# A change to a kernel

A Trainium2 kernel in Tile for eight cores. Each change is traced through the code before it is run; then its result is given, and at the end why.

## The inputs

From the reference program:

~~~python
D_MODEL = 2048
BATCH = 1
SEQ = 256
DEPTH = 2
N_EVEN = (DEPTH + 1) // 2
N_ODD = DEPTH // 2
NORM_EPS = 1e-6
NEG_INF = -1e30
FORCE_SCORE = 1e30
TINY = 1e-30
D_A = D_MODEL
A_DK = 128
A_HEADS = D_A // 128
A_DV = D_A // A_HEADS
A_QK = A_HEADS * A_DK
A_CHUNK = 64
D_B = D_MODEL
B_HEADS = 16
B_DH = D_B // B_HEADS
B_KV = 4
B_HPG = B_HEADS // B_KV
B_KVW = B_KV * B_DH
CMP_LEN = 32
CMP_STRIDE = 16
SEL_LEN = 64
SEL_TOPK = 16
WIN = 512
WIN_QB = 128
SEL_QB = 32
D_RNN = 2560
RG_BLOCKS = 10
RG_BS = D_RNN // RG_BLOCKS
CONV_W = 4
RG_C = 8.0
EVEN_SIZES = (A_QK, A_QK, D_A, D_A, D_B, B_KVW, B_KVW, B_KVW, B_KVW, B_KVW, B_KVW, 3 * B_HEADS, D_B)
EVEN_IN = sum(EVEN_SIZES)
EVEN_SPLIT_AT = tuple(int(v) for v in np.cumsum(EVEN_SIZES)[:-1])
EVEN_MIX = D_A + D_B
kernel_name = "hybrid_hgrn2_nsa_rglru_trunk"
_first_inputs = setup_float32
_narrow_inputs = setup_float32
~~~

The reference program's inputs, by name, type and shape, before any split over the cores:

~~~text
x: bfloat16 [1, 256, 2048]
norm_w: bfloat16 [2, 2048]
final_norm_w: bfloat16 [2048]
even_w_in: bfloat16 [1, 2048, 15408]
even_w_out: bfloat16 [1, 4096, 2048]
hgrn_lb_logits: bfloat16 [1, 2048]
hgrn_norm_w: bfloat16 [1, 2048]
cmp_pe_k: bfloat16 [1, 32, 128]
cmp_w1_k: bfloat16 [1, 4096, 128]
cmp_w2_k: bfloat16 [1, 128, 128]
cmp_pe_v: bfloat16 [1, 32, 128]
cmp_w1_v: bfloat16 [1, 4096, 128]
cmp_w2_v: bfloat16 [1, 128, 128]
odd_w_in: bfloat16 [1, 2048, 5120]
odd_w_out: bfloat16 [1, 2560, 2048]
rg_conv_w: bfloat16 [1, 4, 2560]
rg_conv_b: bfloat16 [1, 2560]
rg_w_a: bfloat16 [1, 10, 256, 256]
rg_b_a: bfloat16 [1, 2560]
rg_w_i: bfloat16 [1, 10, 256, 256]
rg_b_i: bfloat16 [1, 2560]
rg_lambda: bfloat16 [1, 2560]
~~~

## The kernel

This version passes the check below. Parts that the changes do not touch are left out, as marked.

~~~python
import contextlib
import ml_dtypes
import numpy as np
import concourse.bass as bass
from concourse import mybir
BF = mybir.dt.bfloat16
F32 = mybir.dt.float32
AF = mybir.ActivationFunctionType
ALU = mybir.AluOpType
AX = mybir.AxisListType
EPS = 1e-6
TINY = 1e-30
NEG = -1e30
SCALE = 128 ** -0.5
NC_ = 8
ALL8 = ("core_a", "core_b", "hbm")
GROUPS = [list(range(8))]
LEVELS = (1, 2, 4, 8, 16)
def input_shard_spec():
    return {
        "even_w_out": (None, None, ALL8),
        "odd_w_out": (None, None, ALL8),
        "cmp_w1_k": (None, ALL8, None),
        "cmp_w1_v": (None, ALL8, None),
        "cmp_pe_k": (None, ALL8, None),
        "cmp_pe_v": (None, ALL8, None),
        "hgrn_norm_w": (None, ALL8),
        "final_norm_w": (ALL8,),
    }
def _bf(a):
    return np.asarray(a, dtype=np.float32).astype(ml_dtypes.bfloat16)
# ... lines 32 to 52 left out
def kernel(tc, ins, outs):
# ... lines 54 to 56 left out
    V, S, G, T = nc.vector, nc.scalar, nc.gpsimd, nc.tensor
# ... lines 58 to 62 left out
    w_in1 = ins["odd_w_in"]
    quad = pid // 4
    lane = pid % 4
    grp = pid // 2
    with contextlib.ExitStack() as es:
        pool = es.enter_context(tc.tile_pool(name="main", bufs=1))
        psum = es.enter_context(tc.tile_pool(name="psum", bufs=8, space=bass.MemoryType.PSUM))
        SLOT = {
            "wi": "g3", "wg": "wf", "wbg": "wq", "wo0a": "wnq", "wo0b": "wf", "wo1": "wkv",
            "gate6": "xs", "w1sb": "gb", "gate2": "gb", "w1xc": "gc", "gate7": "gc", "mt": "xs", "gate5": "wnq", "w1xa": "xs",  "w1g": "g3", "gate1": "g1", "gate3": "g3", "gate4": "wkv",
            "yo0": "wnq", "yo1": "wf", "junka": "kd", "sgm": "sg", "fs": "sbg", "dg0": "KV", "rb0": "rb0",
            "thg0": "dm0", "thg1": "dm1", "thg2": "PT0", "z": "qself", "dg": "kself", "rb1": "K2_16", "m1": "A",
        }
        l1 = ["a0", "a1", "a2", "hh0", "hh1", "hh2", "tg0", "tg1", "tg2", "gg0", "gg1", "gg2", "x1t", "x2", "sq0", "sq1"]
        l0 = ["Q2_1", "K2_1", "Q2_2", "K2_2", "Q2_4", "K2_4", "f", "kd", "qd", "Q2_8", "K2_8", "Q2_16", "sg", "sbg", "KV", "cb"]
        SLOT.update(zip(l1, l0))
        def sb(name, shape, dt=BF):
            return pool.tile(shape, dt, name=name, tag=SLOT.get(name, name))
        def bank(dt=F32):
            return psum.tile([128, 512 if dt == F32 else 1024], dt, name="ps", tag="ps")
# ... lines 83 to 87 left out
        YW = 258
# ... lines 89 to 101 left out
        def gather(dst, src, **pat):
            s = free_sems.pop(0)
            d = dst if isinstance(dst, bass.AP) else dst[:]
            sr = src if isinstance(src, bass.AP) else src[:]
            inc = cc.remote_dma_broadcast_einops(d, sr, remote_sem=s, **(pat or {"repeat": "R p f -> S p R f"}))
            cc.wait_inc(s, inc, acquire=[d])
# ... lines 108 to 113 left out
        def warm(n):
            ps = psum.tile([128, 512], F32, name="ps", tag="ps")
            for i in range(n):
                T.matmul(ps[:, 0:128], onesr[:, 0:128], onesr[:, 0:128], start=True, stop=True)
# ... lines 118 to 125 left out
        def wslice(w, col, n):
            return w[0, :, bass.ds(col, n)].rearrange("(k p) c -> p k c", p=128)
        def load2(dst, src, n=4, pieces=None):
            k = dst.shape[1] // n
            for i in pieces or range(n):
                nc.sync.dma_start(out=dst[:, i * k:(i + 1) * k, 0:src.shape[2]], in_=src[:, i * k:(i + 1) * k, :])
# ... lines 132 to 139 left out
        prma = sb("prma", [16, 128])
        ch_o = (pid + quad) * 256
        ch_s = quad * 1024 + 1024 + pid * 64
        nc.scalar.dma_start(out=cst[:, 0:128], in_=bfc_d[:, 0:128])
        nc.scalar.dma_start(out=prma[0:16, :], in_=ins["norm_w"][0, :].rearrange("(k p) -> k p", p=128))
        nc.scalar.dma_start(out=cst[:, 128:], in_=bfc_d[:, 128:])
        nc.gpsimd.dma_start(out=lam_[:, 0:2], in_=ins["rg_lambda"][0, bass.ds(ch_o, 256)].rearrange("(k p) -> p k", p=128))
        nc.gpsimd.dma_start(out=lam_[0:64, 2:3], in_=ins["rg_lambda"][0, bass.ds(ch_s, 64)].rearrange("(k p) -> p k", p=64))
        ident = cst[:, 0:128]
        tri = cst[:, 128:256]
        m6 = cst[:, 256:448].rearrange("p (l t) -> p l t", l=6)
        blk = cst[:, 448:576].rearrange("p (j t) -> p j t", j=4)
        cneg = cst[:, 576:606].rearrange("p (t n) -> p t n", t=2)
        def load_out(dst, half):
            load2(dst, ins["even_w_out"][0, half * 2048:(half + 1) * 2048, :].rearrange("(k p) c -> p k c", p=128))
        wq = sb("wq", [128, 16, 256])
        wf = sb("wf", [128, 16, 262])
        wnq = sb("wnq", [128, 16, 256])
        load2(wkv, wslice(w_in0, 10240 + pid * 384, 384), pieces=[1, 2, 3])
        al = sb("al", [128, 260])
        nc.sync.dma_start(out=al[:], in_=al_d[bass.ds(pid, 1), :, :].rearrange("o p c -> p (o c)"))
        slope = al[:, 256:260].bitcast(F32)
        load2(wf, wslice(w_in0, 2048 + pid * 256, 256), n=2)
# ... lines 163 to 174 left out
        def prow(r, n, src):
            nc.gpsimd.dma_start(out=prm[r:r + n, :], in_=src)
        def prow_sh(r, n, src):
            nc.gpsimd.dma_start(out=prm[r:r + n, 0:64], in_=src)
        prow(R_PE, 4, ins["cmp_pe_k"][0])
        prow(R_PE + 4, 4, ins["cmp_pe_v"][0])
        prow(R_GAIN, 2, ins["hgrn_norm_w"][0].rearrange("(k p) -> k p", p=128))
        prow(R_NW1, 2, ins["norm_w"][1, bass.ds(pid * 256, 256)].rearrange("(k p) -> k p", p=128))
        for j in range(4):
            prow(R_CW + 2 * j, 2, ins["rg_conv_w"][0, j, bass.ds(ch_o, 256)].rearrange("(k p) -> k p", p=128))
        prow_sh(R_SH, 4, ins["rg_conv_w"][0, :, bass.ds(ch_s, 64)])
        prow(R_CB, 2, ins["rg_conv_b"][0, bass.ds(ch_o, 256)].rearrange("(k p) -> k p", p=128))
        prow_sh(R_SH + 4, 1, ins["rg_conv_b"][0:1, bass.ds(ch_s, 64)])
        for m in LEVELS:
            G.memset(Q2[m][:], 0.0)
# ... lines 190 to 192 left out
        A = sb("A", [128, 4, 128])
# ... lines 194 to 197 left out
        dum = sb("dum", [128, 2], F32)
        S.activation(dum[:, 0:1], onesf[:, 0:1], AF.Sqrt)
        sm = sb("sm", [128, 4, 3], F32)
        V.memset(sm[:], 1.0)
# ... lines 202 to 211 left out
        def acc(ps, c, w, w0, m, rhs, ks, first, last):
            for k in ks:
                T.matmul(ps[0:m, c:c + 256], w[:, k, w0:w0 + m], rhs(k), start=(first and k == ks[0]), stop=(last and k == ks[-1]))
        ALLK = list(range(16))
        h0 = lambda k: hT[:, k, :]
        kps = [bank() for _ in range(3)]
        def kv_part(q4, js=(0, 1, 2)):
            for j in js:
                acc(kps[j], 0, wkv, j * 128, 128, h0, ALLK[q4 * 4:(q4 + 1) * 4], q4 == 0, q4 == 3)
        for hf in range(2):
            if hf == 1:
                kv_part(0)
            for t in range(2):
                S.activation(junka[:], xs[:, t, hf * 1024:(hf + 1) * 1024], AF.Square, scale=2048 ** -0.5, accum_out=ssp[:, t, hf:hf + 1])
                for g in (2 * hf, 2 * hf + 1):
                    ps = bank(BF)
# ... lines 228 to 237 left out
        V.tensor_tensor(ss0[:], ssp[:, :, 0], ssp[:, :, 1], op=ALU.add)
        S.activation(ss0[:], ss0[:], AF.Sqrt, bias=epst[:, 0:1])
        V.reciprocal(r0[:], ss0[:])
        std = sb("std", [128, 2], F32)
# ... lines 242 to 244 left out
        def row_diag(name, r):
            rb = sb(name + "_b", [128, 2])
            rl = sb(name + "_l", [128, 2], F32)
            d = sb(name, [128, 2, 2, 128])
            V.tensor_copy(rb[:], r)
            for t in range(2):
                V.tensor_scalar(d[:, 0, t, :], ident, r[:, t:t + 1], None, op0=ALU.mult)
            V.tensor_tensor(rl[:], r, rb[:], op=ALU.subtract)
            for t in range(2):
                V.tensor_scalar(d[:, 1, t, :], ident, rl[:, t:t + 1], None, op0=ALU.mult)
            return d
        def row_bcast(ps, d):
            for i in range(2):
                T.matmul(ps[:, 0:256], onesr[:, 0:128], d[:, i, :, :].rearrange("p t c -> p (t c)"), start=(i == 0), stop=(i == 1))
# ... lines 259 to 263 left out
        V.scalar_tensor_tensor(lt[:], lam_[:], -1.0, lam_[:], op0=ALU.mult, op1=ALU.max)
        S.activation(lt[:], lt[:], AF.Exp, scale=-1.0)
        S.activation(lt[:], lt[:], AF.Ln, bias=1.0)
        S.activation(dum[:, 0:1], onesf[:, 0:1], AF.Sigmoid)
        def rstd_of(name, ssum, n, inv):
            ms = sb(name + "_ms", [128, n], F32)
            r = sb(name, [128, n], F32)
            G.tensor_scalar(ms[:], ssum, inv, EPS, op0=ALU.mult, op1=ALU.add)
            G.tensor_tensor(r[:], ms[:], mhalf[:, 0:n], op=ALU.pow)
            return r
        def proj_cm(ps, c, w, w0, m, rhs):
            acc(ps, c, w, w0, m, rhs, ALLK, True, True)
        def both(w):
            ps = bank()
            for h in range(2):
                proj_cm(ps, h * 256, w, h * 128, 128, h0)
            return ps
        def two(ap):
            return ap.rearrange("p (h t) -> p h t", h=2)
# ... lines 283 to 301 left out
        for g, n in enumerate(["rg_b_a", "rg_b_i"]):
            nc.gpsimd.dma_start(out=prb[2 * g:2 * g + 2, :], in_=ins[n][0, bass.ds(ch_o, 256)].rearrange("(k p) -> k p", p=128))
            nc.gpsimd.dma_start(out=prb[4 + g:5 + g, 0:64], in_=ins[n][0:1, bass.ds(ch_s, 64)])
        V.tensor_scalar(cng[:], lam_[:], -1.0, 0.0, op0=ALU.mult, op1=ALU.max)
        V.tensor_tensor(lt[:], lt[:], cng[:], op=ALU.add)
# ... lines 307 to 316 left out
        S.activation(fs[:], f[:], AF.Sigmoid)
        S.activation(kd[:], f[:], AF.Sigmoid, scale=-1.0)
        S.activation(dum[:, 0:1], onesf[:, 0:1], AF.Exp)
        wg = sb("wg", [128, 16, 256])
# ... lines 321 to 327 left out
        E = {1: f[:]}
# ... lines 329 to 333 left out
        for m in (32, 64, 128):
            Q2[m] = sb(f"Q2_{m}", [128, 512 // (2 * m), m])
            K2[m] = sb(f"K2_{m}", [128, 512 // (2 * m), m])
        def level(m, x, X2, half):
            nb = 512 // (2 * m)
            v = lambda tl: tl.rearrange("p (b two m) -> p b two m", two=2, m=m)
            xh = v(x[:])[:, :, half, :]
            dst = v(X2[m][:])[:, :, half, :] if m <= 16 else X2[m][:]
            if half == 0:
                G.tensor_copy(dst, xh)
            else:
                S.activation(dst, xh, AF.Copy)
            if m < 128:
                e = E[m].rearrange("p (b two) -> p b two", two=2)
                V.tensor_tensor(xh, xh, e[:, :, 1 - half:2 - half].to_broadcast([128, nb, m]), op=ALU.mult)
        level(1, kd, K2, 0)
        sgm = sb("sgm", [128, 512], F32)
        ps = both(wq)
        V.tensor_tensor(two(qd[:]), two(ps[:, 0:512]), rb0b, op=ALU.mult)
        S.activation(sgm[:], qd[:], AF.Tanh, scale=0.5)
        level(2, kd, K2, 0)
        V.scalar_tensor_tensor(qd[:], sgm[:], 1.0, qd[:], op0=ALU.add, op1=ALU.mult)
# ... lines 356 to 362 left out
        xo = sb("xo", [128, 2, 256])
        nc.sync.dma_start(out=xo[:], in_=ins["x"][0, :, bass.ds(pid * 256, 256)].rearrange("(t p) c -> p t c", p=128))
        level(8, kd, K2, 0)
        qT = sb("qT", [128, 2, 256])
# ... lines 367 to 377 left out
        def i_evac(t):
            S.activation(vh[:, t, :], ips[t][:, 0:256], AF.Copy, scale=r0h[:, t:t + 1])
            S.activation(gt[:, t, :], ips[t][:, 256:262], AF.Tanh, scale=r0h[:, t:t + 1])
        level(1, sgm, Q2, 1)
        level(16, kd, K2, 0)
# ... lines 383 to 387 left out
        KV = sb("KV", [128, 4, 256])
        for i in (1, 3, 0, 2):
            V.tensor_copy(KV[:, i, :], kvflat[:, bass.ds((8 + 4 * i + grp) * 256, 256)])
        pc = sb("pc", [128, 34], F32)
        V.tensor_copy(pc[:], prps[:, 0:34])
# ... lines 393 to 399 left out
        for s in range(2):
            for g in range(4):
                seg = kvflat[:, bass.ds(pid * 4 + (s * 4 + g) * 256, 228)]
                win = seg.rearrange("p (n x) -> p n x", x=4)
                G.tensor_tensor(
# ... lines 405 to 424 left out
        def score_mm(h, t):
            n = (t + 1) * 128
            qs = qT[:, h, t * 128:(t + 1) * 128]
            sps = bank()
            for b in range(2):
                reg = sps[:, b * 256:b * 256 + n]
                T.matmul(reg, qs, KV[:, 2 * b, 0:n], start=True, stop=True)
            score_ps[h, t] = sps
        def score(h, t):
            i = h * 2 + t
            n = (t + 1) * 128
            sps = score_ps[h, t]
            for b in range(2):
                reg = sps[:, b * 256:b * 256 + n]
                V.tensor_tensor_reduce(reg, reg, mt[:, h, t * 128:t * 128 + n], 1.0, -3e38, ALU.add, ALU.max, mx[:, i, b + 1:b + 2])
            V.tensor_scalar(nm[:, i, 1:3], mx[:, i, 1:3], -SCALE, None, op0=ALU.mult)
            pe_ = sb(f"pe{i}", [128, 2, 256])
            for b in range(2):
                S.activation(pe_[:, b, 0:n], sps[:, b * 256:b * 256 + n], AF.Exp, scale=SCALE, bias=nm[:, i, b + 1:b + 2], accum_out=sm[:, i, b + 1:b + 2])
            pex.append(pe_)
        def cmp_mm():
            ps = bank()
            for s in range(2):
                for l in range(4):
                    T.matmul(ps[:, s * 60:(s + 1) * 60], w1[s][:, l, :], cb[:, s, :, l], start=(l == 0), stop=(l == 3))
            return ps
        def cmp_send(ps):
            pm = sb("pm", [128, 8, 30], F32)
            pmv = pm[:].rearrange("p (g b) (s n) -> p g b s n", b=2, s=2)
            for s in range(2):
                S.activation(pmv[:, :, :, s, :], ps[:, s * 60:(s + 1) * 60].rearrange("p (g n) -> p g n", g=4).unsqueeze(2).to_broadcast([128, 4, 2, 15]), AF.Copy, scale=gate5[:, 0:1])
            gather(pall, pm, rearrange="R P S F -> S P R F")
        sg = sb("sg", [128, 2, 256], F32)
        gps_ = []
        def gate_mm(t):
            gps_.append(bank())
            for k in range(16):
                T.matmul(gps_[t][:, 0:256], hT[:, k, t * 128:(t + 1) * 128], wg[:, k, :], start=(k == 0), stop=(k == 15))
        def gate_act(t):
            S.activation(sg[:, t, :], gps_[t][:, 0:256], AF.Tanh, scale=r0h[:, t:t + 1])
        def gate_mul(t):
            V.scalar_tensor_tensor(sg[:, t, :], sg[:, t, :], 1.0, gps_[t][:, 0:256], op0=ALU.add, op1=ALU.mult)
# ... lines 467 to 484 left out
        def att_sum(h):
            dps = att_ps[h][0]
            dm = sb(f"dm{h}", [128, 2, 6, 32])
            V.tensor_tensor(dm[:], dps[:, 0:384].rearrange("p (s l t) -> p s l t", s=2, l=6), m6.unsqueeze(1).to_broadcast([128, 2, 6, 32]), op=ALU.mult)
            V.tensor_tensor(dm[:, :, 0:3, :], dm[:, :, 0:3, :], dm[:, :, 3:6, :], op=ALU.add)
            att_dm[h] = dm
        def att_place(h):
            dm = att_dm[h]
            yield V.tensor_tensor(dm[:, :, 0, :], dm[:, :, 0, :], dm[:, :, 1, :], op=ALU.add)
            for j in range(4):
                r = slice(j * 32, (j + 1) * 32)
                yield V.tensor_tensor(A[r, h * 2:h * 2 + 2, r], dm[r, :, 0, :], dm[r, :, 2, :], op=ALU.add)
        def att_copy(h):
            bps = att_ps[h][1]
            S.copy(A2[:, h, :], bps[:, 0:128])
            for j in range(2):
                S.copy(A[j * 64:j * 64 + 32, h * 2:h * 2 + 2, j * 64 + 32:j * 64 + 64], bps[j * 64:j * 64 + 32, 256:320].rearrange("p (s t) -> p s t", s=2))
            S.copy(A[0:64, h * 2:h * 2 + 2, 64:128], bps[0:64, 128:256].rearrange("p (s t) -> p s t", s=2))
        def weights():
            V.tensor_scalar(gt[:], gt[:], 0.5, 0.5, op0=ALU.mult, op1=ALU.add)
            V.reciprocal(cf[:, :, 1:3], sm[:, :, 1:3])
            c = cf[:, :, 1:3].rearrange("p (h t) b -> p h t b", h=2)
            V.tensor_tensor(c, c, gt[:].rearrange("p t (h c) -> p h t c", h=2)[:, :, :, 1:3], op=ALU.mult)
        def weigh(h, t, pool_side=False):
            n = (t + 1) * 128
            if pool_side:
                p_ = pex[h * 2 + t][:, :, 0:n]
                G.tensor_tensor(p_, p_, cf[:, h * 2 + t, 1:3].unsqueeze(2).to_broadcast([128, 2, n]), op=ALU.mult)
            else:
                for b in range(2):
                    p_ = pex[h * 2 + t][:, b, 0:n]
                    V.tensor_scalar(p_, p_, cf[:, h * 2 + t, b + 1:b + 2], None, op0=ALU.mult)
# ... lines 517 to 520 left out
        def cmp_sum():
            V.tensor_reduce(hid[:].rearrange("p s n -> p (s n)"), pall[:].rearrange("p r n -> p n r"), axis=AX.X, op=ALU.add)
            S.activation(hs[:], hid[:], AF.Tanh, scale=0.5)
        def cmp_hidden():
            V.scalar_tensor_tensor(hb[:], hs[:], 1.0, hid[:], op0=ALU.add, op1=ALU.mult)
        def cmp_out_mm():
            ps = bank()
            T.matmul(ps[:, 0:15], w2[0][:], hb[:, 0, :], start=True, stop=True)
            T.matmul(ps[0:15, 128:256], hb[:, 1, :], w2[1][:], start=True, stop=True)
            return ps
        def cmp_out_evac(ps):
            V.tensor_scalar(kcT[:], ps[:, 0:15], 0.5, None, op0=ALU.mult)
            V.tensor_scalar(vc[0:15, :], ps[0:15, 128:256], 0.5, None, op0=ALU.mult)
# ... lines 534 to 536 left out
        def cmp_score_mm():
            cps = bank()
            for h in range(2):
                for t in range(2):
                    i = h * 2 + t
                    T.matmul(cps[:, i * 16:i * 16 + 15], qT[:, h, t * 128:(t + 1) * 128], kcT[:], start=True, stop=True)
            return cps
        def cmp_softmax(cps, other):
            next(other)
            V.tensor_tensor(csc[:], cps[:, 0:64].rearrange("p (i n) -> p i n", n=16)[:, :, 0:15], ct[:, :, 0:15], op=ALU.add)
            next(other)
            V.tensor_reduce(mx[:, :, 0:1], csc[:], axis=AX.X, op=ALU.max)
            next(other)
            V.tensor_scalar(nm[:, :, 0:1], mx[:, :, 0:1], -SCALE, 1e27, op0=ALU.mult, op1=ALU.min)
            list(other)
            for i in range(4):
                S.activation(pcx[:, i, :], csc[:, i, :], AF.Exp, scale=SCALE, bias=nm[:, i, 0:1], accum_out=sm[:, i, 0:1])
        def cmp_weigh():
            V.tensor_scalar(sm[:, :, 0:1], sm[:, :, 0:1], 1e-20, None, op0=ALU.max)
            yield V.reciprocal(cf[:, :, 0:1], sm[:, :, 0:1])
            c = cf[:, :, 0:1].rearrange("p (h t) o -> p h t o", h=2)
            V.tensor_tensor(c, c, gt[:].rearrange("p t (h c) -> p h t c", h=2)[:, :, :, 0:1], op=ALU.mult)
            V.tensor_tensor(pcb[:], pcx[:], cf[:, :, 0:1].to_broadcast([128, 4, 15]), op=ALU.mult)
        def cmp_pT():
            tps = bank(BF)
            for i in range(4):
                T.transpose(tps[0:15, i * 128:(i + 1) * 128], pcb[:, i, :], ident)
            V.tensor_copy(PTc[0:15, :], tps[0:15, 0:512])
        PTs = {}
        pt_ps = {}
        def prob_t(h):
            P0, P1 = pex[2 * h], pex[2 * h + 1]
            tps = pt_ps[h] = bank(BF)
            for b in range(2):
                T.transpose(tps[:, b * 384:b * 384 + 128], P0[:, b, 0:128], ident)
                T.transpose(tps[:, b * 384 + 128:b * 384 + 256], P1[:, b, 0:128], ident)
                T.transpose(tps[:, b * 384 + 256:b * 384 + 384], P1[:, b, 128:256], ident)
        def prob_evac(h):
            PT = PTs[h] = sb(f"PT{h}", [128, 2, 384])
            S.activation(PT[:].rearrange("p b n -> p (b n)"), pt_ps[h][:, 0:768], AF.Copy)
# ... lines 577 to 582 left out
        def av_mm(h):
            ops_[h] = o_ = bank()
            vs = lambda s: vh[:, s, h * 128:(h + 1) * 128]
            T.matmul(o_[:, 128:256], A2[:, h, :], vs(0), start=True, stop=False)
            T.matmul(o_[:, 128:256], A[:, h * 2 + 1, :], vs(1), start=False, stop=True)
            T.matmul(o_[:, 0:128], A[:, h * 2, :], vs(0), start=True, stop=True)
        ro = {}
        def o_norm(h):
            for t in range(2):
                S.activation(ojk[:], ops_[h][:, t * 128:(t + 1) * 128], AF.Square, scale=std[:, t:t + 1], accum_out=oss[:, h * 2 + t:h * 2 + t + 1])
        def o_rstd(h):
            ms = sb(f"oms{h}", [128, 2], F32)
            ro[h] = r = sb(f"ro{h}", [128, 2], F32)
            G.tensor_tensor(ms[:], oss[:, 2 * h:2 * h + 2], eps0[:], op=ALU.add)
            G.tensor_tensor(r[:], ms[:], mhalf[:, 0:2], op=ALU.pow)
        def yt_(h):
            for t in range(2):
                V.scalar_tensor_tensor(yt[:, t * 2 + h, :], ops_[h][:, t * 128:(t + 1) * 128], ro[h][:, t:t + 1], sg[:, t, h * 128:(h + 1) * 128], op0=ALU.mult, op1=ALU.mult)
        def ytT(h):
            aps[h] = bank(BF)
            for t in range(2):
                T.transpose(aps[h][:, t * 128:(t + 1) * 128], yt[:, t * 2 + h, :], ident)
        def mixa_(h):
            V.tensor_scalar(mixa[:, h * 256:(h + 1) * 256], aps[h][:, 0:256], col(R_GAIN + h), 0.5, op0=ALU.mult, op1=ALU.mult)
            gather(mixa_all[h], mixa[:, h * 256:(h + 1) * 256])
# ... lines 608 to 610 left out
        def bg_mm(h, ks):
            if ks[0] == 0:
                bgp.append(bank())
            acc(bgp[h], 0, wbg, h * 128, 128, h0, ks, ks[0] == 0, ks[-1] == 15)
        def bg_act(h):
            o = slice(h * 256, (h + 1) * 256)
            V.tensor_tensor(bsg[:, o], bgp[h][:, 0:256], rb0[:], op=ALU.mult)
            S.activation(sbg[:, o], bsg[:, o], AF.Tanh, scale=0.5)
        def bg_mul(h):
            o = slice(h * 256, (h + 1) * 256)
            V.scalar_tensor_tensor(sbg[:, o], sbg[:, o], 1.0, bsg[:, o], op0=ALU.add, op1=ALU.mult)
        mixb = sb("mixb", [128, 512])
        def pv_mm(h):
            PT = PTs[h]
            ops2 = bank()
            T.matmul(ops2[:, 0:256], vc[:], PTc[:, h * 256:(h + 1) * 256], start=True, stop=False)
            for b in range(2):
                T.matmul(ops2[:, 0:256], Vt[:, b, 0, :], PT[:, b, 0:256], start=False, stop=False)
                T.matmul(ops2[:, 128:256], Vt[:, b, 1, :], PT[:, b, 256:384], start=False, stop=(b == 1))
            return ops2
        def mixb_(h, ops2):
            o = slice(h * 256, (h + 1) * 256)
            V.scalar_tensor_tensor(mixb[:, o], ops2[:, 0:256], gate6[:, 0:1] if h else 0.5, sbg[:, o], op0=ALU.mult, op1=ALU.mult)
            gather(mixb_all[h], mixb[:, o])
# ... lines 635 to 647 left out
        gate_mm(0)
        att_mm(0)
        att_mm(1)
        att_copy(0)
        gate_act(0)
        att_copy(1)
        att_sum(0)
        list(att_place(0))
        weights()
        weigh(0, 0, True)
        weigh(1, 0, True)
        cmp_sum()
        weigh(0, 1)
        gate_mm(1)
        gate_act(1)
        S.activation(Vt[:].rearrange("p b t v -> p (b t v)"), vtps[:, 0:512], AF.Copy)
        wo0b = sb("wo0b", [128, 16, 256])
        load_out(wo0b, 1)
        w1x_src = w_in1[0, :, bass.ds((pid + quad) * 256, 256)].rearrange("(k two p) c -> two p k c", two=2, p=128)
        w1s_src = [
            w_in1[0, :, bass.ds(o + quad * 1024 + 1024 + pid * 64, 64)].rearrange("(k two p) c -> two p k c", two=2, p=128) for o in (0, 2560)
        ]
        w1s = []
        def load_w1s(half):
            w1s.append(sb(f"w1s{'ab'[half]}", [128, 8, 128]))
            for i in range(2):
                nc.sync.dma_start(out=w1s[half][:, :, i * 64:(i + 1) * 64], in_=w1s_src[i][half])
        load_w1s(0)
        bg_mm(0, ALLK[:4])
        cmp_hidden()
        weigh(1, 1, True)
        prob_t(0)
        prob_evac(0)
        av_mm(0)
        ps = cmp_out_mm()
        att_sum(1)
        o_norm(0)
        o_rstd(0)
        cmp_out_evac(ps)
        bg_mm(0, ALLK[4:8])
        cps = cmp_score_mm()
        prob_t(1)
        cmp_softmax(cps, att_place(1))
        bg_mm(0, ALLK[8:12])
        av_mm(1)
        bg_mm(0, ALLK[12:])
        o_norm(1)
        prob_evac(1)
        gate_mul(0)
        gate_mul(1)
        yt_(0)
        bg_mm(1, ALLK[:3])
        ytT(0)
        o_rstd(1)
        step = cmp_weigh()
        next(step)
        mixa_(0)
        list(step)
        bg_mm(1, ALLK[3:10])
        bg_act(0)
        yt_(1)
        cmp_pT()
        bg_mm(1, ALLK[10:])
        ytT(1)
        bg_mul(0)
        mixa_(1)
        mb0 = pv_mm(0)
        mixb_(0, mb0)
        bg_act(1)
        mb1 = pv_mm(1)
        bg_mul(1)
        mixb_(1, mb1)
        cwd = sb("cwd", [128, 3, 4, 128])
        for j in range(4):
            for e in range(2):
                G.tensor_scalar(cwd[:, e, j, :], ident, col(R_CW + 2 * j + e), None, op0=ALU.mult)
            G.tensor_scalar(cwd[0:64, 2, j, 0:64], cst[0:64, 0:64], shc(j), None, op0=ALU.mult)
        w1xa = sb("w1xa", [128, 8, 256])
        load2(w1xa, w1x_src[0], n=2)
        xTo = sb("xTo", [128, 2, 256], F32)
        ps = bank(BF)
        for c in range(2):
            for t in range(2):
                T.transpose(ps[:, c * 256 + t * 128:c * 256 + (t + 1) * 128], xo[:, t, c * 128:(c + 1) * 128], ident)
        T.transpose(ps[:, 512:518], prb[:, :], cst[0:6, 0:6])
        S.activation(xTo[:].rearrange("p c t -> p (c t)"), ps[:, 0:512], AF.Copy)
        hgb = sb("hgb", [128, 6], F32)
        V.tensor_scalar(hgb[:], ps[:, 512:518], 0.5, None, op0=ALU.mult)
        xnw = sb("xnw", [128, 2, 256], F32)
        for c in range(2):
            V.tensor_scalar(xnw[:, c, :], xTo[:, c, :], col(R_NW1 + c), None, op0=ALU.mult)
        gate4 = sb("gate4", [128, 1], F32)
        V.memset(gate4[:], 0.5)
        gate3 = sb("gate3", [128, 1], F32)
        V.memset(gate3[:], 1.0)
        yps = [bank(), bank()]
        x1T = sb("x1T", [128, 2, 256], F32)
        z = sb("z", [128, 2, 256])
        sq = [sb(f"sq{c}", [128, 256]) for c in range(2)]
        def ya(c, h):
            for r in range(8):
                T.matmul(yps[c][:, 0:256], wo0a[:, 2 * r + h, c * 128:(c + 1) * 128], mixa_all[h][:, r, :], start=(r == 0 and h == 0), stop=False)
        ya(0, 0)
        ya(1, 0)
        ya(0, 1)
        S.activation(dum[:, 0:1], onesf[:, 0:1], AF.Sqrt)
        for c in range(2):
            for h in range(2):
                for r in range(8):
                    T.matmul(yps[c][:, 0:256], wo0b[:, 2 * r + h, c * 128:(c + 1) * 128], mixb_all[h][:, r, :], start=False, stop=(h == 1 and r == 7))
            if c == 0:
                ya(1, 1)
            if c == 1:
                V.tensor_tensor(x1T[:, c, :], yps[c][:, 0:256], xTo[:, c, :], op=ALU.add)
            V.scalar_tensor_tensor(z[:, c, :], yps[c][:, 0:256], col(R_NW1 + c), xnw[:, c, :], op0=ALU.mult, op1=ALU.add)
            gather(zall[c], z[:, c, :])
            if c == 0:
                V.tensor_tensor(x1T[:, c, :], yps[c][:, 0:256], xTo[:, c, :], op=ALU.add)
            S.activation(sq[c][:], x1T[:, c, :], AF.Square, **({} if c else dict(scale=gate2[:, 0:1])))
            if c == 0:
                load_w1s(1)
                w1xb = sb("w1xb", [128, 4, 256])
                nc.sync.dma_start(out=w1xb[:], in_=w1x_src[1][:, 0:4, :])
        w1x = [w1xa[:, i, :] for i in range(8)] + [w1xb[:, i, :] for i in range(4)]
        w1sl = [w1s[i // 8][:, i % 8, :] for i in range(16)]
        def z1(i):
            return zall[i // 8][:, i % 8, :]
        def wsel(w, i, w0):
            return w[i][:, w0:w0 + 128] if isinstance(w, list) else w[:, 2 * (i % 8) + i // 8, w0:w0 + 128]
        def acc1(ps, w, w0, half, a=0, b=8):
            for i in range(half * 8 + a, half * 8 + b):
                T.matmul(ps[:, 0:256], wsel(w, i, w0), z1(i), start=(i == 0), stop=(i == 15))
        sps_, xps, gps = bank(), [bank(), bank()], [bank(), bank()]
        acc1(sps_, w1sl, 0, 0)
        acc1(xps[0], w1x, 0, 0, 0, 2)
        ssps = bank()
        for t in range(2):
            for c in range(2):
                T.matmul(ssps[:, t:t + 1], sq[c][:, t * 128:(t + 1) * 128], onesr[:, 0:1], start=(c == 0), stop=(c == 1))
        ss1 = sb("ss1", [128, 2], F32)
        V.tensor_scalar(ss1[:], ssps[:, 0:2], gate3[:, 0:1], gate7[:, 0:1], op0=ALU.mult, op1=ALU.mult)
        gather(ss1_all, ss1)
        acc1(xps[0], w1x, 0, 0, 2, 8)
        w1xc = sb("w1xc", [128, 4, 256])
        nc.sync.dma_start(out=w1xc[:], in_=w1x_src[1][:, 4:8, :])
        w1x += [w1xc[:, i, :] for i in range(4)]
        w1g = sb("w1g", [128, 16, 256])
        load2(w1g, wslice(w_in1, 2560 + (pid + quad) * 256, 256))
        wga = [sb(f"wg{n}", [128, 2, 256]) for n in "ai"]
        wgs = [sb(f"wgs{n}", [64, 4, 64]) for n in "ai"]
        for i, n in enumerate("ai"):
            src = ins[f"rg_w_{n}"]
            nc.sync.dma_start(out=wga[i][:], in_=src[0, bass.ds(pid + quad, 1), :, :].rearrange("o (k p) e -> p (o k) e", p=128))
            nc.sync.dma_start(
                out=wgs[i][:],
                in_=src[0, bass.ds(quad * 5 + 4, 1), :, bass.ds(lane * 64, 64)].rearrange("o (k p) e -> p (o k) e", p=64),
            )
        acc1(xps[1], w1x, 128, 0)
        acc1(sps_, w1sl, 0, 1)
        def rstd_fast(name, ssum, n):
            ms = sb(name + "_ms", [128, n], F32)
            r = sb(name, [128, n], F32)
            S.activation(ms[:], ssum, AF.Sqrt, scale=1.0 / 2048, bias=epst[:, 0:1])
            V.reciprocal(r[:], ms[:])
            return r
        ssr1 = sb("ssr1", [128, 2], F32)
        V.tensor_reduce(ssr1[:], ss1_all[:].rearrange("p r t -> p t r"), axis=AX.X, op=ALU.add)
        r1 = rstd_fast("r1", ssr1[:], 2)
        S.activation(dum[:, 0:1], onesf[:, 0:1], AF.Exp)
        dg = row_diag("dg", r1[:])
        sx = sb("sx", [128, 256], F32)
        S.activation(sx[:], sps_[:, 0:256], AF.Copy)
        acc1(xps[0], w1x, 0, 1, 0, 4)
        bcps = bank()
        row_bcast(bcps, dg)
        acc1(xps[0], w1x, 0, 1, 4, 8)
        rb1 = sb("rb1", [128, 256], F32)
        NP = [128, 128, 64]
        xp = [sb(f"xp{e}", [NP[e], 259]) for e in range(3)]
        for e in range(3):
            G.memset(xp[e][:, 0:3], 0.0)
        xc = [sb(f"xc{e}", [NP[e], 256]) for e in range(3)]
        gg = [sb(f"gg{e}", [NP[e], 256], F32) for e in range(3)]
        m1 = sb("m1", [128, 512])
        m1s = sb("m1s", [64, 256])
        xq = sb("xq", [64, 4, 256])
        xsf = mbt[0:64, 0:2048]
        tg = [sb(f"tg{e}", [NP[e], 2, 256], F32) for e in range(3)]
        aa = [sb(f"a{e}", [NP[e], 256], F32) for e in range(3)]
        th = [sb(f"thg{e}", [NP[e], 256], F32) for e in range(3)]
        hh = [sb(f"hh{e}", [NP[e], 256], F32) for e in range(3)]
        mdst = [m1[:, 0:256], m1[:, 256:512], m1s[:]]
        def conv(e):
            n = NP[e]
            ps = bank()
            for j in range(4):
                T.matmul(ps[0:n, 0:256], cwd[0:n, e, j, 0:n], xp[e][:, j:j + 256], start=(j == 0), stop=(j == 3))
            b = col(R_CB + e) if e < 2 else shc(4)
            S.activation(xc[e][:], ps[0:n, 0:256], AF.Identity, bias=b)
        gate_ps = {}
        def gate_in(e, g):
            n = NP[e]
            if g == 0:
                gate_ps[e] = [bank(), bank()]
            reg = gate_ps[e][g][0:n, 0:256]
            if e < 2:
                for k in range(2):
                    T.matmul(reg, wga[g][:, k, e * 128:(e + 1) * 128], xc[k][:], start=(k == 0), stop=(k == 1))
            else:
                for k in range(4):
                    T.matmul(reg, wgs[g][:, k, :], xq[:, k, :], start=(k == 0), stop=(k == 3))
        def gate_tanh(e, g):
            n = NP[e]
            c = 2 * g + e if e < 2 else 4 + g
            S.activation(tg[e][:, g, :], gate_ps[e][g][0:n, 0:256], AF.Tanh, scale=0.5, bias=hgb[0:n, c:c + 1])
        def la_(e):
            n = NP[e]
            V.tensor_scalar(tg[e][:, 0, :], tg[e][:, 0, :], hcn[0:n, e:e + 1], hcn[0:n, e:e + 1], op0=ALU.mult, op1=ALU.add)
        def ig(e):
            V.scalar_tensor_tensor(tg[e][:, 1, :], tg[e][:, 1, :], 1.0, xc[e][:], op0=ALU.add, op1=ALU.mult)
        def gate_exp(e):
            S.activation(aa[e][:], tg[e][:, 0, :], AF.Exp)
        def a2(e):
            V.tensor_tensor(tg[e][:, 0, :], aa[e][:], aa[e][:], op=ALU.mult)
            V.tensor_scalar(tg[e][:, 0, :], tg[e][:, 0, :], 1.0, 0.0, op0=ALU.subtract, op1=ALU.min)
        def gev(e):
            p0, src = (64, sx) if e == 2 else (0, gps[e])
            n = NP[e]
            V.tensor_tensor(gg[e][:], src[p0:p0 + n, 0:256], rb1[p0:p0 + n, :], op=ALU.mult)
        def silu_tanh(e, sc=0.5):
            S.activation(th[e][:], gg[e][:], AF.Tanh, scale=sc[0:NP[e]] if e == 2 else sc)
        def silu_mul(e):
            if e < 2:
                V.scalar_tensor_tensor(gg[e][:], th[e][:], 1.0, gg[e][:], op0=ALU.add, op1=ALU.mult)
            else:
                G.tensor_tensor(th[e][:], th[e][:], gg[e][:], op=ALU.mult)
                G.tensor_tensor(gg[e][:], th[e][:], gg[e][:], op=ALU.add)
        def sqrt_(e):
            S.activation(tg[e][:, 0, :], tg[e][:, 0, :], AF.Sqrt, scale=-1.0)
        def scan_in(e):
            V.scalar_tensor_tensor(tg[e][:, 0, :], tg[e][:, 0, :], 0.25, tg[e][:, 1, :], op0=ALU.mult, op1=ALU.mult)
        def scan_(e):
            V.tensor_tensor_scan(hh[e][:], aa[e][:], tg[e][:, 0, :], 0.0, op0=ALU.mult, op1=ALU.add)
        def uscan(e):
            scan_in(e)
            scan_(e)
        def fin(e, eng):
            eng.tensor_tensor(mdst[e], hh[e][:], gg[e][:], op=ALU.mult)
            gather(m1_all[e] if e < 2 else m1s_all, mdst[e])
        V.tensor_tensor(xp[2][:, 3:259], sx[0:64, :], bcps[0:64, 0:256], op=ALU.mult)
        V.tensor_copy(rb1[:], bcps[:, 0:256])
        V.tensor_tensor(xp[0][:, 3:259], xps[0][:, 0:256], rb1[:], op=ALU.mult)
        acc1(xps[1], w1x, 128, 1, 0, 2)
        conv(2)
        gather(xcs_all, xc[2])
        acc1(xps[1], w1x, 128, 1, 2, 8)
        gev(2)
        V.tensor_tensor(xp[1][:, 3:259], xps[1][:, 0:256], rb1[:], op=ALU.mult)
        conv(0)
        silu_tanh(2, gate4[:, 0:1])
        conv(1)
        wo1 = sb("wo1", [128, 16, 256])
        wo1s = sb("wo1s", [64, 8, 256])
        for q in range(2):
            row = q * 1280
            nc.sync.dma_start(out=wo1[:, q * 8:(q + 1) * 8, :], in_=ins["odd_w_out"][0, row:row + 1024, :].rearrange("(k p) c -> p k c", p=128))
            nc.sync.dma_start(out=wo1s[:, q * 4:(q + 1) * 4, :], in_=ins["odd_w_out"][0, row + 1024:row + 1280, :].rearrange("(k p) c -> p k c", p=64))
        fw = sb("fw", [128, 256])
        nc.sync.dma_start(out=fw[:], in_=ins["final_norm_w"][:].unsqueeze(0).to_broadcast([128, 256]))
        acc1(gps[0], w1g, 0, 0, 0, 4)
        for e in range(2):
            for g in range(2):
                gate_in(e, g)
        gate_tanh(0, 0)
        gate_tanh(0, 1)
        V.tensor_copy(xq[:].rearrange("p r t -> p (r t)"), xsf[:, bass.ds(quad * 1024, 1024)])
        la_(0)
        gate_tanh(1, 0)
        la_(1)
        silu_mul(2)
        for g in range(2):
            gate_in(2, g)
        acc1(gps[0], w1g, 0, 0, 4, 8)
        acc1(gps[0], w1g, 0, 1)
        for half in range(2):
            acc1(gps[1], w1g, 128, half)
        gate_exp(0)
        gate_tanh(1, 1)
        gate_tanh(2, 0)
        ig(0)
        la_(2)
        gate_tanh(2, 1)
        gate_exp(1)
        gate_exp(2)
        a2(0)
        a2(2)
        ig(2)
        G.tensor_tensor(tg[1][:, 0, :], aa[1][:], aa[1][:], op=ALU.mult)
        G.tensor_tensor(hh[1][:], tg[1][:, 1, :], xc[1][:], op=ALU.mult)
        G.tensor_tensor(tg[1][:, 1, :], hh[1][:], xc[1][:], op=ALU.add)
        for e in (2, 0):
            sqrt_(e)
        gev(0)
        scan_in(2)
        V.tensor_scalar(tg[1][:, 0, :], tg[1][:, 0, :], 1.0, 0.0, op0=ALU.subtract, op1=ALU.min)
        scan_(2)
        fin(2, G)
        scan_in(0)
        gev(1)
        scan_(0)
        silu_tanh(0)
        silu_tanh(1)
        silu_mul(0)
        sqrt_(1)
        fin(0, V)
        silu_mul(1)
        uscan(1)
        fin(1, V)
        x1t = sb("x1t", [128, 2, 256], F32)
        ps = bank()
        for t in range(2):
            for c in range(2):
                T.transpose(ps[:, t * 256 + c * 128:t * 256 + (c + 1) * 128], x1T[:, c, t * 128:(t + 1) * 128], idf[:])
        S.activation(x1t[:].rearrange("p t c -> p (t c)"), ps[:, 0:512], AF.Copy)
        S.activation(dum[:, 0:1], onesf[:, 0:1], AF.Sqrt)
        x2 = sb("x2", [128, 2, 256], F32)
        x2j = sb("x2j", [128, 256])
        ops3 = [bank(), bank()]
        warm(24)
        def out1(e, t):
            for r in range(8):
                if e < 2:
                    T.matmul(ops3[t][:, 0:256], m1_all[e][:, r, t * 128:(t + 1) * 128], wo1[:, 2 * r + e, :], start=False, stop=(r == 7 and e == 1))
                else:
                    T.matmul(ops3[t][:, 0:256], m1s_all[:, r, t * 128:(t + 1) * 128], wo1s[:, r, :], start=(r == 0), stop=False)
        for e in (2, 0):
            for t in range(2):
                out1(e, t)
        for t in range(2):
            out1(1, t)
            V.tensor_tensor(x2[:, t, :], ops3[t][:, 0:256], x1t[:, t, :], op=ALU.add)
            ybf = sb(f"yb{t}", [128, YW // 2], F32)
            yb = ybf[:].bitcast(BF)
            S.activation(x2j[:], x2[:, t, :], AF.Square, accum_out=ybf[:, 128:129])
            V.tensor_tensor(yb[:, 0:256], x2[:, t, :], fw[:], op=ALU.mult)
            gather(y_all32[:, t], ybf)
        for t in range(2):
            ssr2 = sb(f"ssr2{t}", [128, 1], F32)
            V.tensor_reduce(ssr2[:], y_all32[:, t, :, 128], axis=AX.X, op=ALU.add)
            r2 = rstd_fast(f"r2{t}", ssr2[:], 1)
            yo = sb(f"yo{t}", [128, 2048])
            for eng, a, b in ((V, 0, 4), (S, 6, 8), (V, 4, 6)):
                dst = yo[:, a * 256:b * 256].rearrange("p (r c) -> p r c", c=256)
                src = y_all[t][:, a:b, 0:256]
                if eng is V:
                    V.tensor_scalar(dst, src, r2[:, 0:1], None, op0=ALU.mult)
                else:
                    S.activation(dst, src, AF.Copy, scale=r2[:, 0:1])
                nc.sync.dma_start(out=out[0, t * 128:(t + 1) * 128, a * 256:b * 256], in_=yo[:, a * 256:b * 256])
~~~

## The check

Each version is built for the chip and then run in the instruction-level simulator with its race detector on. The run must end, and the outputs must be finite and agree with the reference within bounds. A version can fail by a data race, a semaphore race, a deadlock, NaN or inf, wrong values, a read of memory that it has not written, or a refusal by the build. The simulator fills memory that was never written with NaN and refuses most reads of bytes that still belong to an earlier tile. Tile gives a tile its slot at its first write; tiles of one tag take their slots in the order in which the code first writes them, while other ready work may be reordered; a deadlock over slots is found when the kernel is built.

## Change 1, to the kernel above

~~~diff
--- before.py
+++ after.py
@@ -845,14 +845,13 @@
             b = col(R_CB + e) if e < 2 else shc(4)
             S.activation(xc[e][:], ps[0:n, 0:256], AF.Identity, bias=b)
         gate_ps = {}
-        def gate_in(e, g):
+        def gate_in(e, g, k=0):
             n = NP[e]
-            if g == 0:
+            if g == 0 and k == 0:
                 gate_ps[e] = [bank(), bank()]
             reg = gate_ps[e][g][0:n, 0:256]
             if e < 2:
-                for k in range(2):
-                    T.matmul(reg, wga[g][:, k, e * 128:(e + 1) * 128], xc[k][:], start=(k == 0), stop=(k == 1))
+                T.matmul(reg, wga[g][:, k, e * 128:(e + 1) * 128], xc[k][:], start=(k == 0), stop=(k == 1))
             else:
                 for k in range(4):
                     T.matmul(reg, wgs[g][:, k, :], xq[:, k, :], start=(k == 0), stop=(k == 3))
@@ -883,9 +882,9 @@
                 G.tensor_tensor(th[e][:], th[e][:], gg[e][:], op=ALU.mult)
                 G.tensor_tensor(gg[e][:], th[e][:], gg[e][:], op=ALU.add)
         def sqrt_(e):
-            S.activation(tg[e][:, 0, :], tg[e][:, 0, :], AF.Sqrt, scale=-1.0)
-        def scan_in(e):
-            V.scalar_tensor_tensor(tg[e][:, 0, :], tg[e][:, 0, :], 0.25, tg[e][:, 1, :], op0=ALU.mult, op1=ALU.mult)
+            S.activation(tg[e][:, 0, :], tg[e][:, 0, :], AF.Sqrt, scale=-0.0625)
+        def scan_in(e, eng=V):
+            eng.tensor_tensor(tg[e][:, 0, :], tg[e][:, 0, :], tg[e][:, 1, :], op=ALU.mult)
         def scan_(e):
             V.tensor_tensor_scan(hh[e][:], aa[e][:], tg[e][:, 0, :], 0.0, op0=ALU.mult, op1=ALU.add)
         def uscan(e):
@@ -902,9 +901,9 @@
         gather(xcs_all, xc[2])
         acc1(xps[1], w1x, 128, 1, 2, 8)
         gev(2)
+        silu_tanh(2, gate4[:, 0:1])
         V.tensor_tensor(xp[1][:, 3:259], xps[1][:, 0:256], rb1[:], op=ALU.mult)
         conv(0)
-        silu_tanh(2, gate4[:, 0:1])
         conv(1)
         wo1 = sb("wo1", [128, 16, 256])
         wo1s = sb("wo1s", [64, 8, 256])
@@ -914,54 +913,53 @@
             nc.sync.dma_start(out=wo1s[:, q * 4:(q + 1) * 4, :], in_=ins["odd_w_out"][0, row + 1024:row + 1280, :].rearrange("(k p) c -> p k c", p=64))
         fw = sb("fw", [128, 256])
         nc.sync.dma_start(out=fw[:], in_=ins["final_norm_w"][:].unsqueeze(0).to_broadcast([128, 256]))
-        acc1(gps[0], w1g, 0, 0, 0, 4)
-        for e in range(2):
+        silu_mul(2)
+        for k in range(2):
             for g in range(2):
-                gate_in(e, g)
+                for e in range(2):
+                    gate_in(e, g, k)
+        V.tensor_copy(xq[:].rearrange("p r t -> p (r t)"), xsf[:, bass.ds(quad * 1024, 1024)])
+        for g in range(2):
+            gate_in(2, g)
+        for half in range(2):
+            acc1(gps[0], w1g, 0, half)
+        for half in range(2):
+            acc1(gps[1], w1g, 128, half)
         gate_tanh(0, 0)
-        gate_tanh(0, 1)
-        V.tensor_copy(xq[:].rearrange("p r t -> p (r t)"), xsf[:, bass.ds(quad * 1024, 1024)])
         la_(0)
         gate_tanh(1, 0)
         la_(1)
-        silu_mul(2)
-        for g in range(2):
-            gate_in(2, g)
-        acc1(gps[0], w1g, 0, 0, 4, 8)
-        acc1(gps[0], w1g, 0, 1)
-        for half in range(2):
-            acc1(gps[1], w1g, 128, half)
+        gate_tanh(0, 1)
         gate_exp(0)
-        gate_tanh(1, 1)
         gate_tanh(2, 0)
-        ig(0)
+        a2(0)
         la_(2)
         gate_tanh(2, 1)
         gate_exp(1)
         gate_exp(2)
-        a2(0)
+        ig(0)
+        G.tensor_tensor(tg[1][:, 0, :], aa[1][:], aa[1][:], op=ALU.mult)
         a2(2)
         ig(2)
-        G.tensor_tensor(tg[1][:, 0, :], aa[1][:], aa[1][:], op=ALU.mult)
-        G.tensor_tensor(hh[1][:], tg[1][:, 1, :], xc[1][:], op=ALU.mult)
-        G.tensor_tensor(tg[1][:, 1, :], hh[1][:], xc[1][:], op=ALU.add)
-        for e in (2, 0):
+        gev(0)
+        V.tensor_scalar(tg[1][:, 0, :], tg[1][:, 0, :], 1.0, 0.0, op0=ALU.subtract, op1=ALU.min)
+        for e in (2, 0, 1):
             sqrt_(e)
-        gev(0)
+        silu_tanh(0)
+        gate_tanh(1, 1)
+        silu_tanh(1)
         scan_in(2)
-        V.tensor_scalar(tg[1][:, 0, :], tg[1][:, 0, :], 1.0, 0.0, op0=ALU.subtract, op1=ALU.min)
+        scan_in(0, G)
         scan_(2)
-        fin(2, G)
-        scan_in(0)
+        fin(2, V)
+        scan_(0)
         gev(1)
-        scan_(0)
-        silu_tanh(0)
-        silu_tanh(1)
         silu_mul(0)
-        sqrt_(1)
         fin(0, V)
+        ig(1)
+        scan_in(1)
+        scan_(1)
         silu_mul(1)
-        uscan(1)
         fin(1, V)
         x1t = sb("x1t", [128, 2, 256], F32)
         ps = bank()
~~~

### Trace

1. The diff, hunk by hunk.
 - Hunk 1: `gate_in` gains `k=0`. For e < 2 one call issues one matmul; banks are made when `g == 0 and k == 0`. Touches PSUM tag "ps", `wga`, `xc`.
 - Hunk 2: `sqrt_` takes scale -0.0625. `scan_in` becomes a plain product on a chosen engine, dropping the 0.25. Touches `tg[e]`.
 - Hunk 3: `silu_tanh(2, gate4[:, 0:1])` moves ahead of the `xp[1]` product. Touches `th[2]`, `gg[2]`, `gate4` (tag "wkv").
 - Hunk 4: reordering from `silu_mul(2)` to `fin(1, V)`. The `xq` copy and both `acc1(gps...)` move. `gate_tanh(1, 1)`, the `silu_tanh` calls, `gev(0)` and the scans move. Two GpSimd ops on `hh[1]` give way to `ig(1)`. `scan_in(0, G)` and `fin(2, V)` change engine.

2. Hunk 1, run by hand. Do the interleaved accumulation groups disturb one another? Trip k=0, g=0, e=0 makes two banks and writes `gate_ps[0][0]` with start=True. Trip k=0, g=0, e=1 makes two more and writes `gate_ps[1][0]`. Trips k=0, g=1 write `gate_ps[0][1]` and `gate_ps[1][1]`, with no new banks. The last trip, k=1, g=1, e=1, adds into `gate_ps[1][1]` with start=False, stop=True. The Trainium skill's PSUM page says a first matmul clears bits over its own 2 KiB bank on the quadrants written. Four open groups in four separate tiles, each padded to one bank, therefore keep their sums. For e=2 the loop `for k in range(4)` rebinds k after the test, so g=0 makes the banks and g=1 reuses them.

3. Are there banks enough? The new PE order first writes four gate banks, two for e=2, then `gps[0]` and `gps[1]`: eight tiles against `bufs=8`. Earlier holders are `xps`, `sps_`, `ssps`, `bcps` and the three conv banks. Their last readers are the `xp` products, the `sx` copy, the `ss1` product, the `rb1` copy and the Identity activations. All of these stand before and need nothing from the gate matmuls. The eight slots come free, so no cycle is seen. Later `bank()` calls are served once the `gate_tanh` and `gev` reads finish.

4. Operands of the gate matmuls. With k=0 they read `xc[0]` from `conv(0)`, with k=1 `xc[1]` from `conv(1)`; both precede. `gate_in(2, g)` reads `xq`, whose copy from `xsf` now stands just before it. `gather(xcs_all, xc[2])` was issued earlier, after `conv(2)`. The copy sits earlier on VectorE and may stall `la_(0)`, but the gather's data needs only `conv(2)`, so nothing waits in a circle on the printed lines.

5. Hunk 2 values. The old product was sqrt(-x) · 0.25 · tg1. The new one is sqrt(-0.0625·x) · tg1 = 0.25 · sqrt(-x) · tg1. The argument is capped by `op1=ALU.min` with 0.0, so the scaled input is not negative. All three e now go through this `sqrt_` and this `scan_in`, so no 0.25 is lost or doubled. `scan_in(0, G)` has fp32 SBUF operands only, which GpSimd may touch.

6. Hunk 3. `gate4` shares tag "wkv" with `wo1`. Its last reader, `silu_tanh(2, ...)`, still stands before `wo1`'s first DMA, so that slot is released. `gg[2]` was written by `gev(2)` on the line directly above, and `th[2]` is written whole. `silu_mul(2)` on GpSimd follows later.

7. Hunk 4, the e=0 and e=2 chains.
 - e=0: `gate_tanh(0, 0)`, `la_(0)`, `gate_tanh(0, 1)`, `gate_exp(0)`, `a2(0)`, `ig(0)`, `sqrt_(0)`, `scan_in(0, G)`, `scan_(0)`. Each read follows its write.
 - e=2: `gate_tanh(2, 0)`, `la_(2)`, `gate_tanh(2, 1)`, `gate_exp(2)`, `a2(2)`, `ig(2)`, `sqrt_(2)`, `scan_in(2)`, `scan_(2)`, `fin(2, V)`. Complete, with `gg[2]` ready from `silu_mul(2)`.

8. The e=1 chain. `gate_exp(1)` reads `tg[1][:, 0, :]` before GpSimd squares `aa[1]` into it. VectorE then subtracts and caps, and `sqrt_(1)` follows. `gate_tanh(1, 1)` fills `tg[1][:, 1, :]` before `ig(1)`, which computes (tanh + 1)·xc, the same value as the two removed GpSimd ops. `scan_in(1)`, `scan_(1)` and `fin(1, V)` follow in order.

9. The silu side: who writes `gg[e]` before `silu_tanh(e)` reads it? For e=0, `gev(0)` stands before the cap and the `sqrt_` loop, and `silu_tanh(0)` comes after that loop. That one is covered.
 For e=1 the new order is:
 `silu_tanh(0)`, `gate_tanh(1, 1)`, `silu_tanh(1)`, `scan_in(2)`, `scan_in(0, G)`, `scan_(2)`, `fin(2, V)`, `scan_(0)`, `gev(1)`.
 `silu_tanh(1)` is `S.activation(th[e][:], gg[e][:], AF.Tanh, scale=...)` and reads all of `gg[1]`. The only producer is `gev(1)`: `V.tensor_tensor(gg[e][:], src[p0:p0 + n, 0:256], rb1[p0:p0 + n, :], op=ALU.mult)`, six calls later.

10. Does anything else write `gg[1]` first? `gg` is created by `sb(f"gg{e}", ...)` with no memset. `silu_mul(1)` writes it only near the end. In the old order `gev(1)` stood above both `silu_tanh` calls; only e=0 had its `gev` hoisted with the tanh.
 Could the scheduler put it right? Dependencies follow the order in which the code traces accesses. A read traced before the write makes the write wait on the read, never the reverse.

11. What does the read find? `gg1` maps to tag "K2_8", whose slot held layer 0's `K2[8]`. A tile gets its slot at its first write, and `gg[1]` has none at this point. The read meets a tile with no written bytes, or bytes of the old `K2[8]`; either way it is an unwritten or foreign read. If the values did get through, `silu_mul(1)` would use a wrong tanh, but that comes later.

12. Remaining places. Gather order stays `m1s_all`, `m1_all[0]`, `m1_all[1]`, so semaphores are taken in the same sequence. `hh[1]` loses its early scratch use and is first written by `scan_(1)`. `gev(1)` reads `gps[1]` after both halves of its accumulation.

13. Weighing. Banks, accumulation groups, scaling and the e=0 and e=2 chains close. The one fault is certain on every schedule: `silu_tanh(1)` reads `gg[1]` before `gev(1)`, its first writer. The forecast is a refusal over a read of memory not yet written; a build stop over the tile's missing slot is the less likely form of the same fault.

Verdict before the run: it reads memory that it has not written, or goes out of bounds (chance of passing: 3 in 100).

### Result

The version read memory that it had not written, or went out of bounds.

~~~text
concourse.bass_interp.WorkerFailure: Worker process crashed during simulation: 2 (exit code 1), 3 (exit code 1), 4 (exit code 1), 5 (exit code 1), 6 (exit code 1), 7 (exit code 1), 8 (exit code 1)
Worker 2 raised RuntimeError: Attempt to read data for sbuf tensor gg1_1284 (id: 169) accessed memory that's potentially conflicting with
- K2_8_158 (line 80, id: 21)
(The other workers' errors are in this exception's `raised`, and on stderr.)
~~~

## Trying a fix

Steps 9 to 11 found it: worker 2's refused read of `gg1_1284` (id 169) is `silu_tanh(1)` ahead of `gev(1)`. The conflicting `K2_8_158` (line 80, id 21) is the old holder of tag "K2_8". Hoisting `gev(1)` keeps the new tanh order.

~~~diff
--- before.py
+++ after.py
@@ -948,4 +948,5 @@
         silu_tanh(0)
         gate_tanh(1, 1)
+        gev(1)
         silu_tanh(1)
         scan_in(2)
@@ -954,5 +955,4 @@
         fin(2, V)
         scan_(0)
-        gev(1)
         silu_mul(0)
         fin(0, V)
~~~

`gev(1)` now writes `gg[1]` whole before `silu_tanh(1)` reads it, after both halves of `gps[1]` and the `rb1` copy. `K2[8]` has no printed use left, so its slot is free. No tile or bank is added. `gg[0]`, `gg[2]`, `tg`, `th` and `hh` are all written before their reads. The remaining risk is a second fault hidden by the first, in the eight-bank sequence or a left-out line; it looks small. Chance of passing: 90 in 100.

The patched version passed the check.

The run confirms that `gev(1)` ahead of `silu_tanh(1)` removes the refused read and that no second fault shows; the patched version was not run on a chip. The patch cures the fault. It gives up the change's place for `gev(1)` behind `scan_(0)`, so that product no longer follows the first scans in the code. Moving `silu_tanh(1)` below `gev(1)` is the other place to mend, at the price of its early tanh.

## Why change 1 failed

The deciding rule comes from the check's text: the simulator refuses most reads of bytes that still belong to an earlier tile. Before change 1, `gev(1)` stood above `silu_tanh(1)` and protected the read.

A chip would be harmed too (not run): by the code, `silu_mul(1)` would multiply `gg[1]` by one plus the tanh of stale data, and `fin(1, V)` would send the result on.

The trace in hindsight. The forecast was right. Steps 9 and 10 decided it, and both hold.

One step is loose. Step 4 says "the gather's data needs only `conv(2)`": `gather(xcs_all, xc[2])` is a default `repeat` push, so its data also needs the peers' sends, 16 counts in all. That step further rests on left-out lines, since the tie between `xcs_all` and `mbt` is not printed. Its claim that the copy "sits earlier on VectorE" is false: in both orders the `xq` copy is the VectorE line between the `xp[1]` product and `la_(0)`, and only its place against other engines' lines changed.

The message settles step 11's alternative in favour of the earlier tile's bytes, and step 13's doubt against a build stop. The patched version passes, which bears out for the simulator that step 3's bank sequence and the scaling of step 5 hold up.

To carry over. When a reordering hoists a run of similar calls, such as `silu_tanh(0)` and `silu_tanh(1)`, check for each index that its own producer, here `gev(e)`, still stands ahead of the read, above all where the tile reuses an older tile's tag.
